# A change to a kernel

A Trainium2 kernel in raw Bass. Each change is traced through the code before it is run; then its result is given, and at the end why.

## The inputs

From the reference program:

~~~python
D_MODEL = 1024
BATCH = 1
SEQ = 512
DEPTH = 2
N_A_LAYERS = DEPTH // 2
N_B_LAYERS = DEPTH - N_A_LAYERS
SSM_EXPAND = 2
D_INNER = SSM_EXPAND * D_MODEL
SSM_HEAD_DIM = 64
SSM_HEADS = D_INNER // SSM_HEAD_DIM
SSM_GROUPS = 4
SSM_STATE = 128
CONV_WIDTH = 4
CHUNK = 256
CONV_DIM = D_INNER + 2 * SSM_GROUPS * SSM_STATE
SSM_IN_DIM = D_INNER + CONV_DIM + SSM_HEADS
MLA_HEADS = 16
QK_NOPE = 64
QK_ROPE = 32
V_HEAD = 64
Q_LORA = 384
KV_LORA = 256
ROPE_BASE = 10000.0
Q_BLOCK = 128
MLA_IN_DIM = Q_LORA + MLA_HEADS * V_HEAD
EPS = 1e-6
DEPTH_2 = 1
CHUNK_2 = 128
A_WIDTH = D_MODEL
A_HEADS = 8
A_HEAD_DIM = A_WIDTH // A_HEADS
B_WIDTH = D_MODEL
B_GROUPS = 16
B_GROUP_DIM = B_WIDTH // B_GROUPS
CONV_WIDTH_2 = 3
D_FF = ((8 * D_MODEL // 3 + 127) // 128) * 128
N_IN = 2 * A_WIDTH + 3 * B_WIDTH + 2 * D_MODEL
_drawn_inputs = setup_inputs
def setup_inputs(seed=0):
    out = dict(first_inputs(seed))
    for name, value in second_inputs(seed + 1).items():
        if name != "x":
            out[name + "_2"] = value
    return out
def setup_inputs(seed=0):
    import zlib
    import numpy as np
    out = dict(_drawn_inputs(seed))
    spreads = {}
    factors = {'g_pre': 3.906,
     'ssm_conv_b': 4.161,
     'ssm_g_out': 6.064,
     'kv_g_in': 8.0,
     'kv_g_latent': 8.0,
     'mla_g_q': 8.0,
     'g_final': 82.313,
     'sgu_norm_2': 100.375,
     'sgu_b_2': 92.041,
     'ffn2_norm_2': 20.116,
     'ssm_D': 2.926,
     'ffn1_norm_2': 8.0,
     'mix_norm_2': 3.879,
     'conv_w_2': 3.138,
     'w_proj_b_2': 3.172}
    for name, (base, spread) in spreads.items():
        noise = np.random.default_rng([zlib.crc32(name.encode()), seed]).standard_normal(out[name].shape)
        drawn = base * np.exp(spread * noise) if base else spread * noise
        out[name] = __import__('jax').numpy.asarray(drawn.astype(out[name].dtype))
    for name, factor in factors.items():
        out[name] = (out[name] * factor).astype(out[name].dtype)
    return out
~~~

## The kernel

This version passes the check below. Parts that the changes do not touch are left out, as marked.

~~~python
from collections import defaultdict
from contextlib import ExitStack
import numpy as np
import concourse.bass as bass
from concourse import mybir
F32 = mybir.dt.float32
F32R = mybir.dt.float32r
BF16 = mybir.dt.bfloat16
I32 = mybir.dt.int32
ACT = mybir.ActivationFunctionType
ALU = mybir.AluOpType
AX = mybir.AxisListType
# ... lines 13 to 217 left out
        self.bank, self.full, self.empty, self.before, self.top = {}, {}, {}, {}, {}
    def place(self, key, bank, full, empty):
        self.bank[key], self.full[key], self.empty[key] = bank, full, empty
        self.before[key] = self.top.get(bank)
# ... lines 222 to 247 left out
def build_in(nc, dr, out, top):
# ... lines 249 to 286 left out
    before = low("before", [128, 128], F32, ph2)
# ... lines 288 to 995 left out
    def _(e):
# ... lines 997 to 999 left out
        def hi():
            j = n_hi[0]
            n_hi[0] += 1
            if j >= len(seq) or j in DVE_HI:
                return
            w.wait_ge(s_hi, j)
            w.wait_ge(s_raw[j % NR], 16 * (j // NR + 1))
            if j >= NS:
                w.wait_ge(s_unit, j - NS + 1)
            e.activation(wr[j % NS][:, 0:width(j)], raw[j % NR][:, 0:width(j)], ACT.Copy).then_inc(s_hi, 1)
# ... lines 1010 to 1081 left out
        def first_mixer():
            done = False
            for what, n, *more in steps:
                if what == "tile":
                    if n != 32 and not done:
                        hi()
# ... lines 1088 to 1103 left out
                elif what == "decay":
                    hi()
# ... lines 1106 to 1110 left out
            for k in range(8):
                hi()
# ... lines 1113 to 1118 left out
            for u in range(8):
                hi()
# ... lines 1121 to 1132 left out
        def latents():
            for k in range(4):
                hi()
# ... lines 1136 to 1144 left out
            for i, n in enumerate(MLA_ORDER):
                if i < 10:
                    hi()
                if i == 0:
                    for t in range(2):
                        w.wait_ge(s_craw, t + 1)
                        w.wait_ge(s_rot, 1)
                        e.activation(CK[:, 0, t, :], craw[t], ACT.Copy, scale=col("kv_g_latent", t)).then_inc(s_ckhi, 1)
                        square(("ck", t), craw[t])
                if n < 3:
                    w.wait_ge(s_craw, 3 + n)
                    e.activation(CQ[:, 0, n, :], craw[2 + n], ACT.Copy, scale=col("g_q", n)).then_inc(s_cqhi, 1)
                    w.wait_ge(*reduced["ck"])
                    square(("cq", n), craw[2 + n])
                else:
                    w.wait_ge(s_sg, n - 2)
                    e.activation(SG[:, n - 3, :], SG[:, n - 3, :], ACT.Silu).then_inc(s_sgs, 1)
                if i == 0:
                    hi()
            for hf in range(2):
                hi()
                for i in range(4):
                    w.wait_ge(*bk.full["v", hf, i])
                    w.wait_ge(s_cols, 16)
                    e.activation(VT[:, i, 512 * hf:512 * hf + 512], PB[bk.bank["v", hf, i]][:, :], ACT.Copy,
                                 scale=RT[:, i:i + 1]).then_inc(s_vt, 1)
        def turned(h, piece, c0, c1):
            b = bk.bank["pt", h, piece - 1]
            w.wait_ge(s_turn, 3 * h + piece)
            if h >= 2:
                w.wait_ge(s_val, h // 2)
            e.activation(PT[h % 2][:, c0:c1], PB[b][:, 0:c1 - c0], ACT.Copy).then_inc(s_pt, 1)
        def attended(j):
            w.wait_ge(s_ot, j + 1)
            x_hi(j, OT[:, :], None)
        def attention():
            hi()
            hi()
            for h in range(18):
                if h >= 2:
                    turned(h - 2, 1, 0, 512)
                    turned(h - 2, 2, 512, 1024)
                if h >= 4 and h % 2 == 0:
                    attended(h // 2 - 2)
                if 1 <= h <= 16:
                    pp, sm = PP[(h - 1) % 3], st4[(h - 1) % 3]
                    w.wait_ge(s_tot, h)
                    for i in range(3):
                        p = pp[:, POFF[i]:POFF[i] + 128 * (i + 1)]
                        m = e.activation(p, p, ACT.Copy, scale=sm[:, 3, i:i + 1])
                    m.then_inc(s_pwa, 1)
                if h >= 2:
                    turned(h - 2, 3, 1024, 1280)
                if h < 16:
                    pp, sm = PP[h % 3], st4[h % 3]
                    w.wait_ge(s_low, h + 1)
                    if h >= 3:
                        w.wait_ge(s_turn, 3 * (h - 3) + 3)
                    for i, b, at in ((3, 2, 0), (2, 3, 0), (0, 3, 384), (1, 4, 0)):
                        n = 128 * (i + 1)
                        e.activation(pp[:, POFF[i]:POFF[i] + n], PB[b][:, at:at + n], ACT.Exp, bias=sm[:, 1, i:i + 1],
                                     scale=SCALE, accum_out=sm[:, 2, i:i + 1]).then_inc(s_exp, 1)
                if h < 11 and h % 4 in (1, 2) or h == 13:
                    hi()
            attended(7)
            w.wait_ge(s_gain, 1)
            for n in range(6):
                hi()
                w.wait_ge(s_res, 8 + n + 1)
                square(("m1", n), H[:, n, :])
                square(("m2", n), H[:, n, :], col("g_final", n))
            hi()
            w.wait_ge(s_res, 15)
            for t in range(7):
                w.wait_ge(s_mlo, t + 1)
                x_hi(t, H[:, t, :], gain2[:, t:t + 1])
            w.wait_ge(s_res, 16)
            w.wait_ge(*whole("mla_out", 7))
            x_hi(7, H[:, 7, :], gain2[:, 7:8])
            for n in (6, 7):
                square(("m1", n), H[:, n, :])
                square(("m2", n), H[:, n, :], col("g_final", n))
        def ffn(f, gain):
            for j in range(2 * FT):
                hi()
                for i in ffn_turn(f, j):
                    t = i // 2
                    if i % 2 == 0:
                        w.wait_ge(s_ga, FT * f + t + 1)
                        e.activation(GAS[f][t % 2][:, :], GAS[f][t % 2][:, :], ACT.Silu).then_inc(s_gs, 1)
                    else:
                        w.wait_ge(s_hg, FT * f + t + 1)
                        e.activation(HRS[f][:, t, :], UPS[f][t % 2][:, :], ACT.Copy).then_inc(s_hhi, 1)
            for c in range(KT):
                for n in range(3):
                    hi()
                if f == 0 or c < KT - 1:
                    after_residual(2 * f + 2, c, ("mx", "fin")[f], 5, gain)
        def second_mixer():
            for hf in range(2):
                for k in range(4 + hf):
                    hi()
                for i in range(4):
                    part = VG[:, i, 512 * hf:512 * hf + 512]
                    w.wait_ge(*bk.full["vg", hf, i])
                    w.wait_ge(s_cols, 32)
                    e.activation(part, PB[bk.bank["vg", hf, i]][:, :], ACT.Gelu_apprx_tanh,
                                 scale=RN[:, i:i + 1]).then_inc(s_vg, 1)
                    w.wait_ge(s_vg, 4 * hf + i + 1)
                    e.activation(SQ[i % 2][:, :], part, ACT.Square, accum_out=vs[:, i, hf:hf + 1]).then_inc(s_vsq, 1)
            for j in range(10):
                if 1 <= j < 8:
                    hi()
                if j >= 2:
                    i = (j - 2) % 3
                    w.wait_ge(s_gu, j - 1)
                    e.activation(YA[:, 0, j - 2, :], G1[i][:, :], ACT.Copy).then_inc(s_yahi, 1)
                if j < 8:
                    w.wait_ge(s_ug, j + 1)
                    e.activation(UG[:, j, :], UG[:, j, :], ACT.Gelu_apprx_tanh).then_inc(s_ugg, 1)
            for j in range(8):
                for _ in range(3):
                    hi()
                w.wait_ge(s_cwx, j + 1)
                e.activation(YB[:, 0, j, :], CW[j % 2][:, :], ACT.Copy).then_inc(s_ybhi, 1)
            for j in range(8):
                for p in range(2):
                    hi()
                    x = (CW if p == 0 else TP)[j % 2][:, 0:S]
                    w.wait_ge(s_e, 2 * j + p + 1)
                    e.activation(x, x, ACT.Sigmoid).then_inc(s_es, 1)
                    hi()
                w.wait_ge(s_mg, j + 1)
                e.activation(MG[:, 0, j, :], CW[j % 2][:, :], ACT.Copy).then_inc(s_mghi, 1)
            for n in range(8):
                hi()
                after_residual(3, n, "f2", 6, "ffn2_norm")
        e.dma_start(vec[:, :], dr["vec"]).then_inc(s_vec, 16)
        e.dma_start(DW[:, :, :], dr["dt_w"]).then_inc(s_dw, 16)
        w.wait_ge(s_warm, 1)
        e.activation(RQ[:, :], RQ[:, :], ACT.Square)
        w.wait_ge(s_vec, 16)
        for t in range(KT):
            w.wait_ge(s_x[t], 16)
            x_hi(t, H[:, t, :], col("g_pre0", t))
            if t == 0:
                hi()
        hi()
        for t in range(KT):
            if t == 6:
                hi()
            e.activation(xsq[t], H[:, t, :], ACT.Square).then_inc(s_xsq, 1)
        e.activation(negA[:, :], col("A_log"), ACT.Exp).then_inc(c.up(), 1)
        first_mixer()
        latents()
        attention()
        ffn(0, "mix_norm")
        second_mixer()
        ffn(1, None)
        def last_root(p):
            k = slice(2 * p, 2 * p + 2)
            w.wait_ge(s_sv, taken[f"fin{p}"])
            e.activation(SS[:, k], SV[:, k], ACT.Sqrt).then_inc(s_lastroot, 1)
        last_root(0)
        tk = slice(256, 512)
        for n in POOL_OUT:
            w.wait_ge(s_fin, n + 1)
            e.activation(H[:, n, tk], H[:, n, tk], ACT.Copy, scale=col("final_norm", n)).then_inc(s_prescale, 1)
# ... lines 1313 to 1319 left out
    def _(e):
# ... lines 1321 to 1323 left out
        def lo():
            j = n_lo[0]
            n_lo[0] += 1
            if j >= len(seq):
                return
            if j in DVE_HI:
                w.wait_ge(s_hi, j)
                w.wait_ge(s_raw[j % NR], 16 * (j // NR + 1))
                w.wait_ge(s_unit, j - NS + 1)
                e.tensor_copy(wr[j % NS][:, 0:width(j)], raw[j % NR][:, 0:width(j)]).then_inc(s_hi, 1)
            if j in POOL_LO:
                return
            w.wait_ge(s_lo, j)
            w.wait_ge(s_hi, j + 1)
            e.tensor_tensor(wl[j % NS][:, 0:width(j)], raw[j % NR][:, 0:width(j)],
                            wr[j % NS][:, 0:width(j)].bitcast(F32), ALU.subtract).then_inc(s_lo, 1)
# ... lines 1340 to 1582 left out
        def first_mixer():
            for what, n, *more in steps:
                if what == "tile":
                    for x in more[0]:
                        gate(*x)
                    if n not in (32, 36, 16):
                        lo()
                    for _, x in sorted(more[1], key=lambda x: x[0]):
                        side(*x)
                    if n in (36, 16):
                        lo()
# ... lines 1594 to 1622 left out
            for k in range(8):
# ... lines 1624 to 1626 left out
                lo()
# ... lines 1628 to 1633 left out
            for u in range(8):
# ... lines 1635 to 1637 left out
                lo()
# ... lines 1639 to 1647 left out
        def latents():
            for k in range(4):
                if k == 0:
                    residual(0, 7, ("ob", 3))
                lo()
# ... lines 1653 to 1662 left out
            for i, n in enumerate(MLA_ORDER):
                if i < 10:
                    lo()
# ... lines 1666 to 1707 left out
                if i == 0:
                    lo()
# ... lines 1710 to 1713 left out
            for hf in range(2):
                lo()
# ... lines 1716 to 1720 left out
        def project(h):
            for kind, g, i in pieces[h + 1]:
                if kind == "q":
                    if i < 2:
                        lo()
                    o = PB[bk.bank["q", g, i]]
                    qt, last = QT[i], QT[3 + g % 2]
                    w.wait_ge(*bk.full["q", g, i])
                    w.wait_ge(s_tq, 1)
                    if g:
                        w.wait_ge(s_sc, 4 * (4 * g - 4 + i) + 4)
                    if g >= 2:
                        w.wait_ge(s_sc, 4 * (4 * g - 5) + 4)
                    e.tensor_tensor(qt[0:96, :], o[0:96, :], TQ[0:96, :], ALU.mult)
                    e.tensor_tensor(qt[96:128, :], o[64:96, :], TA[64:96, :], ALU.mult).then_inc(s_qt, 1)
                    if i < 2:
                        e.tensor_tensor(last[32 * i:32 * i + 32, :], o[96:128, :], TS[96:128, :],
                                        ALU.mult).then_inc(s_qe, 1)
                    else:
                        e.tensor_tensor(last[64:96, :], o[96:128, :], TA[96:128, :], ALU.mult)
                        e.tensor_tensor(last[96:128, :], o[96:128, :], TQ[96:128, :], ALU.mult).then_inc(s_qt, 1)
                else:
                    o = PB[bk.bank["k", g, i]]
                    w.wait_ge(*bk.full["k", g, i])
                    w.wait_ge(*row_at["ck"])
                    for p in range(2):
                        h = 4 * g + 2 * i + p
                        if h >= 4:
                            w.wait_ge(s_sc, 4 * (h - 4) + 4)
                        e.tensor_tensor(KH[h % 4][0:64, :], o[64 * p:64 * p + 64, :], RK[64 * p:64 * p + 64, :],
                                        ALU.mult).then_inc(s_kh, 1)
        def attention():
            project(-1)
            for h in range(18):
                if h < 16:
                    sm = st4[h % 3]
                    if h >= 3:
                        w.wait_ge(s_pwa, h - 2)
                    for i, b, at, full in ((3, 2, 0, 1), (2, 3, 0, 3), (0, 3, 384, 3), (1, 4, 0, 4)):
                        n = 128 * (i + 1)
                        w.wait_ge(s_sc, 4 * h + full)
                        m = e.tensor_reduce(sm[:, 0, i:i + 1], PB[b][:, at:at + n], AX.X, ALU.max)
                    m.then_inc(c.up(), 1)
                    w.wait_ge(c.h, c.n)
                    e.tensor_scalar(sm[:, 1, :], sm[:, 0, :], -SCALE, None, ALU.mult).then_inc(s_low, 1)
                if 1 <= h <= 16:
                    pp, sm = PP[(h - 1) % 3], st4[(h - 1) % 3]
                    p = pp[:, POFF[3]:POFF[3] + 512]
                    w.wait_ge(s_tot, h)
                    e.tensor_scalar(p, p, sm[:, 3, 3:4], None, ALU.mult).then_inc(s_pwd, 1)
                if h < 16:
                    project(h)
                if h == 13:
                    lo()
                if h < 16:
                    sm = st4[h % 3]
                    w.wait_ge(s_exp, 4 * h + 4)
                    e.reciprocal(sm[:, 3, :], sm[:, 2, :]).then_inc(s_tot, 1)
                if h >= 4 and h % 2 == 0:
                    x_lo(3, h // 2 - 2, OT[:, :], None)
                if h >= 2 and h % 2 == 1:
                    j = h // 2 - 1
                    w.wait_ge(*bk.full["o", j])
                    w.wait_ge(s_sgs, 8)
                    e.tensor_tensor(OT[:, :], PB[7][:, :], SG[:, j, :], ALU.mult).then_inc(s_ot, 1)
            x_lo(3, 7, OT[:, :], None)
            a, b = cols["g_final"][0], cols["ffn1_norm"][0]
            e.tensor_tensor(gain2[:, :], vec[:, a:a + KT], vec[:, b:b + KT], ALU.mult).then_inc(s_gain, 1)
            w.wait_ge(s_gain, 1)
            for n in range(7):
                residual(1, n, ("mo", n))
                lo()
                if 2 <= n < 6:
                    fold("m1", n - 1)
                    fold("m2", n - 1)
            for t in range(8):
                if t == 6:
                    residual(1, 7, ("mo", 7))
                x_lo(4, t, H[:, t, :], gain2[:, t:t + 1])
            for n in (5, 6):
                fold("m1", n)
                fold("m2", n)
        def ffn_side(f, j):
            if f == 0 and j == 0:
                fold("m1", 7)
# ... lines 1806 to 1811 stand in the diff
                w.wait_ge(c.h, c.n)
                mean_row("m2", None, SQ[1])
                e.tensor_tensor(QV[0:32, :], QV[0:32, :], QW[0:32, :], ALU.mult).then_inc(c.up(), 1)
                w.wait_ge(c.h, c.n)
                e.tensor_scalar(QV[0:32, :], QV[0:32, :], 1.0 / D, EPS, ALU.mult, ALU.add).then_inc(c.up(), 1)
                w.wait_ge(c.h, c.n)
                row_root(QB)
                e.tensor_tensor(QB[0:32, 0:16], QB[0:32, 0:16], QA[0:32, 0:16], ALU.mult).then_inc(c.up(), 1)
                w.wait_ge(c.h, c.n)
                send_row("both", QB)
            if f == 0 and READY[0] + 6 <= j < READY[0] + 10:
                w.wait_ge(*row_at["first"])
                for n in (2 * (j - READY[0] - 6), 2 * (j - READY[0] - 6) + 1):
                    e.scalar_tensor_tensor(out=H[:, n, :], in0=H[:, n, :], scalar=col("g_final", n), in1=RX[:, :],
                                           op0=ALU.mult, op1=ALU.mult).then_inc(s_hn, 1)
            if f == 1 and j == 0:
                fold("f2", 7)
                row_norm("f2", D)
# ... lines 1830 to 1836 stand in the diff
                    ga, hu = GAS[f][t % 2][:, :], UPS[f][t % 2][:, :]
                    o = PB[bk.bank[name, up, t]]
                    w.wait_ge(*bk.full[name, up, t])
                    w.wait_ge(*row_at["both" if f == 0 else "f2"])
                    if not up:
                        e.tensor_tensor(ga, o[:, :], RS[:, :], ALU.mult).then_inc(s_ga, 1)
                        continue
                    e.tensor_tensor(hu, o[:, :], RS[:, :], ALU.mult).then_inc(s_up, 1)
                    w.wait_ge(s_up, FT * f + t + 1)
                    w.wait_ge(s_gs, FT * f + t + 1)
                    e.tensor_tensor(hu, hu, ga, ALU.mult).then_inc(s_hg, 1)
                    w.wait_ge(s_hhi, FT * f + t + 1)
                    e.tensor_tensor(HLS[f][:, t, :], hu, HRS[f][:, t, :].bitcast(F32), ALU.subtract).then_inc(s_hlo, 1)
            for n in range(KT):
                for _ in range(3):
                    lo()
                w.wait_ge(s_hn, 8)
                if f == 0 or n < KT - 1:
                    residual(2 * f + 2, n, (name, 2, n), half=True)
                    after_residual(n, ("mx", "fin")[f], 5, gain)
        def second_mixer():
            for hf in range(2):
                for k in range(4):
                    lo()
                    if k == 0 and hf == 0:
                        fold("mx", 7)
                    if k == 1 and hf == 0:
                        row_norm("mx", D)
            lo()
            w.wait_ge(s_vsq, 8)
            e.tensor_tensor(vr[:, :], vs[:, :, 0], vs[:, :, 1], ALU.add).then_inc(c.up(), 1)
            w.wait_ge(c.h, c.n)
            e.tensor_scalar(SV[:, :], vr[:, :], 1.0 / D, EPS, ALU.mult, ALU.add).then_inc(c.up(), 1)
            w.wait_ge(c.h, c.n)
            newton(RT, s_vroot)
            w.wait_ge(s_vroot, 1)
            for i in range(4):
                m = e.tensor_scalar(VG[:, i, :], VG[:, i, :], RT[:, i:i + 1], None, ALU.mult)
            m.then_inc(s_vgn, 1)
            for j in range(10):
                if 1 <= j < 8:
                    lo()
                if j >= 2:
                    k = j - 2
                    o = PB[bk.bank["mt", k]]
                    g1 = G1[k % 3]
                    w.wait_ge(*bk.full["mt", k])
                    w.wait_ge(s_bias, 16)
                    e.scalar_tensor_tensor(out=g1[:, :].rearrange("p (c q) -> p c q", c=4),
                                           in0=o[:, :].rearrange("p (c q) -> p c q", c=4), scalar=col("sgu_norm", k),
                                           in1=BB[:, 128 * k:128 * k + 128].unsqueeze(1).to_broadcast([128, 4, 128]),
                                           op0=ALU.mult, op1=ALU.add).then_inc(s_g1, 1)
                    w.wait_ge(s_g1, k + 1)
                    w.wait_ge(s_ugg, k + 1)
                    e.tensor_tensor(g1[:, :], g1[:, :], UG[:, k, :], ALU.mult).then_inc(s_gu, 1)
                    w.wait_ge(s_yahi, k + 1)
                    e.tensor_tensor(YA[:, 1, k, :], g1[:, :], YA[:, 0, k, :].bitcast(F32), ALU.subtract).then_inc(s_yalo, 1)
                if j < 8:
                    w.wait_ge(*bk.full["ug", j])
                    w.wait_ge(*row_at["mx"])
                    e.tensor_tensor(UG[:, j, :], PB[bk.bank["ug", j]][:, :], RS[:, :], ALU.mult).then_inc(s_ug, 1)
            for i in range(2):
                e.memset(TP[i][:, 0:1], 0.0)
                m = e.memset(TP[i][:, S + 1:S + 2], 0.0)
            m.then_inc(c.up(), 1)
            w.wait_ge(c.h, c.n)
            for j in range(8):
                i = j % 2
                mid, cw = TP[i][:, 1:S + 1], CW[i][:, :]
                lo()
                w.wait_ge(*bk.full["c1", j])
                e.tensor_tensor(C1[:, :], PB[bk.bank["c1", j]][:, :], RS[:, :], ALU.mult).then_inc(s_c1, 1)
                lo()
                w.wait_ge(s_c1, j + 1)
                w.wait_ge(*bk.full["mid", j])
                e.tensor_tensor(mid, PB[bk.bank["mid", j]][:, :], C1[:, :], ALU.mult).then_inc(s_mid, 1)
                w.wait_ge(s_mid, j + 1)
                e.tensor_tensor(mid, mid, RS[:, :], ALU.mult).then_inc(c.up(), 1)
                w.wait_ge(c.h, c.n)
                e.tensor_scalar(cw, TP[i][:, 0:S], col("conv_w2", 3 * j), None, ALU.mult).then_inc(c.up(), 1)
# ... lines 1917 to 1920 left out
                lo()
# ... lines 1922 to 1928 left out
            for j in range(8):
                for p in range(2):
                    x = (CW if p == 0 else TP)[j % 2][:, 0:S]
                    i = 2 * j + p + 1
                    lo()
                    w.wait_ge(*bk.full["e", j, p])
                    e.tensor_tensor(x, PB[bk.bank["e", j, p]][:, :], RS[:, :], ALU.mult).then_inc(s_e, 1)
                    lo()
# ... lines 1937 to 1944 left out
            for n in range(8):
                lo()
# ... lines 1947 to 1954 left out
        for t in range(KT):
            x_lo(0, t, H[:, t, :], col("g_pre0", t))
            if t == 0:
# ... lines 1958 to 1961 left out
                lo()
        lo()
# ... lines 1964 to 1968 left out
        lo()
# ... lines 1970 to 2209 left out
~~~

## The check

Each version is built for the chip and then run in the instruction-level simulator with its race detector on. The run must end, and the outputs must be finite and agree with the reference within bounds. A version can fail by a data race, a semaphore race, a deadlock, NaN or inf, wrong values, a read of memory that it has not written, or a refusal by the build. The simulator fills memory that was never written with NaN and refuses most reads of bytes that still belong to an earlier tile.

## Change 1, to the kernel above

~~~diff
--- before.py
+++ after.py
@@ -1806,6 +1806,7 @@
                 fold("m2", 7)
                 mean_row("m1", D, SQ[0])
             if f == 0 and j == 1:
+                lo()
                 row_root(QA)
                 send_row("first", QA)
                 e.tensor_tensor(QW[0:32, :], QA[0:32, 0:16], QA[0:32, 0:16], ALU.mult).then_inc(c.up(), 1)
@@ -1830,7 +1831,8 @@
         def ffn(f, gain):
             name = f"ffn{f + 1}"
             for j in range(2 * FT):
-                lo()
+                if f == 1 or j != 14:
+                    lo()
                 ffn_side(f, j)
                 for i in ffn_turn(f, j):
                     up, t = i % 2, i // 2
~~~

### Trace

1. The diff. Hunk one: in `ffn_side`, for `f == 0 and j == 1`, one `lo()` is put ahead of `row_root(QA)`. Hunk two: in the vector engine's `ffn`, the per-turn `lo()` is skipped for `f == 0, j == 14`. Touched: counter `n_lo`, slots `wr`, `wl`, `raw`, and semaphores `s_lo`, `s_hi`, `s_raw`, `s_unit`. No new buffer, shape or bank.

2. Call count. D_FF is (2730 + 127)//128 * 128 = 2816, so FT = 22 and there are 44 turns. One call is added and one removed, so `n_lo` is the same from turn 15 on. Every unit still gets its `lo` once and in order, so `s_lo` keeps its values.

3. What the shift does. Let B be `n_lo` on entering `ffn(0)`. Before: turn j treats unit B+j. After: turn 0 treats B, turn 1 treats B+1 and B+2, turn j in 2..13 treats B+j+1, turn 14 none, turn 15 treats B+15.

4. Is the scalar engine aligned with the vector engine at B? Startup shows three `hi()` and three `lo()`. `latents`: 4+10+1+2 = 17 on both. `attention`: scalar 2, then h = 1, 2, 5, 6, 9, 10, 13, then 6+1, giving 16; vector two q pieces for each of four groups, one at h == 13, then 7, giving 16. `first_mixer` is partly left out; its visible parts pair up, with `decay` and `done` unresolved. Later phases pair too (9, 7, 24, 32, 8). Equal counts at B are the natural reading: scalar turn j makes `hi` B+j.

5. Does the vector now wait on a later scalar turn? `lo` has `w.wait_ge(s_hi, j + 1)`. At vector turn j in 2..13 that asks for `hi` of unit B+j+1, which the scalar issues at the top of its turn j+1. Before that it must pass `for i in ffn_turn(f, j)` of turn j: `w.wait_ge(s_ga, FT * f + t + 1)` or `w.wait_ge(s_hg, FT * f + t + 1)`.

6. Who raises those? The vector's own loop for turn j: `e.tensor_tensor(ga, ...).then_inc(s_ga, 1)` and the `s_hg` multiply, both after that turn's `lo()`. For any non-empty turn in 1..13, vector `lo` waits for the scalar's next `hi`, and the scalar waits for the vector's later product. In-order queues cannot escape that.

7. Turn 1 alone: "both" is sent inside this block, so turn 0 has no item. If turn 1 is empty, the scalar passes to turn 2 and makes `hi` B+2, subject to `s_unit`. The added call by itself may therefore go through.

8. Could turns 2..13 all be empty? `ffn_turn` and `READY` are left out. PSUM has 8 banks of 512 fp32, one [128, 512] gate or up tile each. Three startup calls suggest the conversion leads use by about three units, so at turn 13 `w.wait_ge(s_unit, j - NS + 1)` needs roughly 17 - NS first-FFN units finished. No evacuation by then would need NS of at least 9. One slot is `wr` plus `wl`, 4 KiB each, thus 72 KiB, beside HRS and HLS at 22*512*4 = 45056 bytes each, the hi/lo halves at 32 KiB and H at 16 KiB: about 208 KiB, the usable space, before `raw`. So items very probably start earlier. The `READY[0] + 6` to `READY[0] + 10` window also fits an early start.

9. Exits through the sets: a unit in `DVE_HI` gets its `hi` from the vector, and one in `POOL_LO` without that returns before the `s_hi` wait. Both sets are left out. To save the change, every non-empty turn up to 13 would have to meet one of them.

10. Data hazards: `wl[j % NS]` is written only after `s_hi` reaches j+1, and `hi` itself waited for `s_unit` of the slot's previous unit. That closes reuse. `lo` touches neither QA nor QW, and `c.up()` pairs are not split: the added call comes before `row_root`.

11. Weighing: values, slots and semaphore ownership stay intact. The fault is the circular wait of steps 5 and 6, certain once one ordinary unit meets a non-empty turn in 1..13. The left-out schedule leaves some doubt. The forecast is a hang in the first FFN.

Verdict before the run: it deadlocks (chance of passing: 30 in 100).

### Result

The version deadlocked.

~~~text
DeadlockException: Deadlock detected!
simulate(): machine quiescent with 8 timeline(s) still parked — deadlock:
  Core 0: DVE waits for ACT, ACT waits for DVE.
  Core 0: DVE is stuck at I-13924 (TensorTensor, kernel.py:1338): s_hi (Sem118) is 96 and must be >= 97. ACT I-10896 (Activation, kernel.py:1009) would add 1, but comes 3 instructions after I-10890, where ACT is stuck; 208 more instructions would add to it.
  Core 0: ACT is stuck at I-10890 (Activation, kernel.py:1234): s_ga (Sem217) is 0 and must be >= 1. DVE I-13927 (TensorTensor, kernel.py:1844) would add 1, but comes 2 instructions after I-13924, where DVE is stuck; 43 more instructions would add to it.
  Core 0: PL is stuck at I-15843 (DMACopy, kernel.py:2088): s_row4 (Sem129) is 5 and must be >= 6. DVE I-14413 (StreamTranspose, kernel.py:1391) would add 1, but comes 297 instructions after I-13924, where DVE is stuck; 1 more instruction would add to it.
  Core 0: SP is stuck at I-259 (DMACopy, kernel.py:589): s_lo (Sem119) is 96 and must be >= 97. DVE I-13924 (TensorTensor, kernel.py:1338) would add 1, but DVE is stuck at it; 208 more instructions would add to it.
  Core 0: PE is stuck at I-4091 (EventSemaphore, just before kernel.py:628): s_ga (Sem217) is 0 and must be >= 1. DVE I-13927 (TensorTensor, kernel.py:1844) would add 1, but comes 2 instructions after I-13924, where DVE is stuck; 43 more instructions would add to it.
~~~

## Trying a fix

Steps 5 and 6 found it: DVE's `lo` needs s_hi 97 at 96, while ACT needs s_ga 1 at 0, due two instructions later. The added call evidently passed, so `j != 14` pays back too late; turn 2 pays back before any gate product.

~~~diff
--- before.py
+++ after.py
@@ -1832,5 +1832,5 @@
             name = f"ffn{f + 1}"
             for j in range(2 * FT):
-                if f == 1 or j != 14:
+                if f == 1 or j != 2:
                     lo()
                 ffn_side(f, j)
~~~

Turn 1 still converts an extra unit ahead of `row_root(QA)`. Turn 2 then makes no call, so from turn 3 `n_lo` matches the original and no product sits behind the scalar engine's next `hi`. The total stays unchanged. The added call needs a turn 1 without items, and the short distance to the `s_ga` product indicates that it went through. Left-out schedules leave a small risk of another wait or race. Chance of passing: 93 in 100.

The patched version passed the check.

The pass confirms that a payback in turn 2 breaks the circular wait and that the added `lo()` in turn 1 goes through. The patch cures the fault and keeps the early call. It gives up the vector engine's one-unit lead in later turns, since the call moved up is now turn 2's and no longer turn 14's. The run does not show which turn stalled, and the patched version was not run on a chip.

## Why change 1 failed

The deciding rule comes from the code and the Trainium skill's architecture overview and PSUM page: engines synchronise only through semaphores, and the ScalarE and VectorE queues are strict FIFO. Before the change, both engines made the call for a unit at the top of the same turn, ahead of the gate products, so the waits on products that the scalar engine had to pass before its `hi` were for products that the vector engine makes before its own `lo` for that unit. A chip would hang too (not run).

The trace in hindsight. Steps 5 and 6 decided it, and step 7 allowed for the added call to go through when turn 1 is empty. The patched version's pass shows that the call goes through. In the failed run the stalled `lo` stands two instructions ahead of the first gate product, which leaves no room for the block of turn 1 between them, so the stall came after turn 1 and turn 1 held no gate product.

Step 4 rested on left-out `first_mixer` calls, and step 8 guessed slot size, `NS` and conversion lead. The result does not give those figures, but it shows what mattered: the vector engine was one unit ahead, and a non-empty turn fell inside the shifted range. It also settles step 9 for the stalled unit: its `hi` belongs to ACT and its subtract to DVE, so it lies in neither `DVE_HI` nor `POOL_LO`.

To carry over. When one engine's paced call is moved between loop turns, find the partner engine's call for the same unit, and check whether the partner must first pass a wait that this engine satisfies only after the moved call.
